# A change to a kernel

A Trainium2 kernel in raw Bass. Each change is traced through the code before it is run; then its result is given, and at the end why.

## The inputs

From the reference program:

~~~python
D_MODEL = 1024
BATCH = 1
SEQ = 256
DEPTH = 1
PLE_DIM = 256
BRANCH_WIDTH = D_MODEL // 2
N_BRANCH = 3
FOX_HEAD_DIM = 64
FOX_HEADS = BRANCH_WIDTH // FOX_HEAD_DIM
FOX_WIDTH = FOX_HEADS * FOX_HEAD_DIM
FOX_BLOCK = 128
SC_WIDTH = BRANCH_WIDTH
SC_KERNEL = 3
DN_HEAD_DIM = 128
DN_HEADS = BRANCH_WIDTH // DN_HEAD_DIM
DN_WIDTH = DN_HEADS * DN_HEAD_DIM
DN_CONV = 4
DN_CHUNK = 64
D_FF = 128 * ((8 * D_MODEL // 3 + 127) // 128)
FFN_CONV = 3
EPS = 1e-6
IN_SIZES = (3 * FOX_WIDTH, FOX_HEADS, 3 * SC_WIDTH, 3 * DN_WIDTH, DN_HEADS, DN_HEADS, DN_WIDTH, N_BRANCH * D_MODEL)
IN_WIDTH = sum(IN_SIZES)
DEPTH_2 = 2
CHUNK = 64
N_EVEN = (DEPTH_2 + 1) // 2
N_ODD = DEPTH_2 // 2
RMS_EPS = 1e-6
DIFF_HEADS = 4
DIFF_HEAD_DIM = 64
DIFF_V_DIM = 2 * DIFF_HEAD_DIM
DIFF_WIDTH = DIFF_HEADS * DIFF_V_DIM
Q_BLOCK = 128
POOL_WINDOWS = (2, 4, 8, 16)
POOL_GROUPS = len(POOL_WINDOWS)
POOL_WIDTH = D_MODEL // 2
POOL_GROUP_DIM = POOL_WIDTH // POOL_GROUPS
GLA_HEADS = 4
def setup_inputs(seed=0):
    out = dict(first_inputs(seed))
    for name, value in second_inputs(seed + 1).items():
        if name != "x":
            out[name + "_2"] = value
    return out
def setup_inputs(seed=0):
    import zlib
    import numpy as np
    out = dict(_drawn_inputs(seed))
    spreads = {}
    factors = {'fox_q_gain': 8.0,
     'fox_k_gain': 8.0,
     'dn_norm_gain': 6.541,
     'g_ffn': 3.455,
     'g_ple': 200.0,
     'norm_ffn_2': 2.971,
     'norm_final_2': 22.958,
     'ab_lambda_2': 5.118,
     'ab_subln_2': 31.518,
     'gla_b_gk_2': 3.81,
     'gla_norm_2': 200.0,
     'pool_scale_2': 6.47}
    for name, (base, spread) in spreads.items():
        noise = np.random.default_rng([zlib.crc32(name.encode()), seed]).standard_normal(out[name].shape)
        drawn = base * np.exp(spread * noise) if base else spread * noise
        out[name] = jnp.asarray(drawn.astype(out[name].dtype))
    for name, factor in factors.items():
        out[name] = (out[name] * factor).astype(out[name].dtype)
    return out
~~~

## The kernel

This version passes the check below. Parts that the changes do not touch are left out, as marked.

~~~python
import math
from contextlib import ExitStack
import concourse.bass as bass
from concourse import mybir
P = 128
ALU = mybir.AluOpType
ACT = mybir.ActivationFunctionType
AX = mybir.AxisListType
F32 = mybir.dt.float32
F32R = mybir.dt.float32r
UNIT = 2048
RAW = 3
# ... lines 13 to 17 left out
def build(nc, a):
    T, D = a["x"].shape[1:]
    TT = T // P
    KD = D // P
    FH, FD = a["b_fox_f"].shape[1], a["fox_q_gain"].shape[1]
# ... lines 23 to 32 left out
    NCH = T // CH
# ... lines 34 to 47 left out
    NSM = FH + 2 * DH
# ... lines 49 to 52 left out
    def add(kind, src, act, needs, groups, **more):
        free = [(g, taken[g]) for g in groups if more.get("first", True)]
        units.append(dict(kind=kind, src=src, act=act, needs=needs, free=free, **more))
# ... lines 56 to 60 left out
        before = [u for u in units if u["kind"] in "CB"]
        bank = 5 if before and before[-1]["kind"] == "C" and before[-1]["bank"] == 4 else 4
# ... lines 63 to 65 left out
    def units_t(w, c0, act, g, needs):
        return [add("T", rows_by_tile(w, 512 * h, 512, c0, 512), act, needs, [f"g{g}"], bank=2 * g,
# ... lines 68 to 76 left out
    def product(u, *then):
        order.append(("mm", u, 0))
        flush()
        order.append(("mm", u, 1))
# ... lines 81 to 85 left out
    def weave(fill, mixed):
        pending = []
        halves_ = [(u, part, then) for u, *then in fill for part in range(2)]
        scale, credit, done = len(halves_) / sum(n for n, _ in mixed), 0.0, 0
        def put(u, part, then):
            order.append(("mm", u, part))
# ... lines 92 to 109 left out
        for n, s in mixed:
# ... lines 111 to 137 left out
    step("norm", 0, [("x_in0", 16), ("x_in1", 16)])
    h_ready = [("norm_lo", KD)]
    for j in range(3):
        us = units_t(w_in, o_fox + 512 * j, "h", j % 2, h_ready)
        product(us[0])
        product(us[1], ("fox_qkv", j, us[-1], after(f"g{j % 2}")))
        if j == 0:
            step("load_params")
    flush()
    step("params")
    fill = []
    convs = {}
    for e in range(3 * DW // 256):
        u = unit_c(w_in, o_dn + 256 * e, "h", h_ready)
        convs["dn", e] = len(convs)
        fill.append((u, ("dn", e, convs["dn", e], u)))
    for e in range(BT // 2):
        for part in (1, 2, 0):
            u = unit_c(w_in, o_sc + part * SW + 256 * e, "h", h_ready)
# ... lines 157 to 163 stand in the diff
    def branch(n, g, need):
        bank, groups = (4, ["c4", "c5"]) if n < NB - 1 else (2 * g, [f"g{g}"])
        u = unit_b(a["w_branch"][0][n], 512 * g, "a", BT * n, [(need, 2)], bank, groups)
        return (u, ("merge", n, g, 0, u), ("merge", n, g, 1, u))
    fill = []
    for e in range(DW // 256):
        u = unit_c(w_in, o_z + 256 * e, "h", h_ready)
        fill.append((u, ("z", e, u)))
    products = {1: (0, 0), 3: (0, 1), 5: (1, 0), 8: (1, 1)}
    for e in range(NB * D // 256):
        if e == 8:
            early = len(fill)
        u = unit_c(w_in, o_gate + 256 * e, "h", h_ready)
        fill.append((u, ("gate", e, u)))
        if e in products:
            fill.append(branch(*products[e], ("fox_lo", "sc_lo")[products[e][0]]))
    mixed = [(0, ("dn_square",)), (0, ("dn_cum",)), (2, ("dn_unit",)), (1, ("dn_scale",))]
    for t in range(TT):
        mixed += [(4 if t == 0 else 1, ("dn_tok", t)), (1, ("dn_decay", t)), (1, ("dn_kk", t)), (2, ("dn_x0", t))]
    for l in range(1, 6):
        mixed += [(0.5, ("dn_y", 0, l)), (0, ("dn_y", 1, l)), (0.5, ("dn_z", 0, l)), (0, ("dn_z", 1, l))]
    mixed += [(1, ("dn_sol", 0)), (0, ("dn_sol", 1))]
    weave(fill[:early], mixed)
    mixed = []
    for c in range(NCH):
        mixed += [(1, ("dn_new", c)), (1, ("dn_state", c))]
        if c % 2:
            mixed += [(0, ("dn_sum", c // 2))]
    mixed += [(0, ("dn_out", 0)), (3, ("dn_out", 1))]
    weave(fill[early:], mixed)
# ... lines 194 to 207 left out
    step("norm", 1, [after("g0"), after("g1")])
    downs = {}
    NF = UPT // 2
    for c in range(NF + 1):
        if c < NF:
            for part in range(2):
                u = unit_c(a["w_up"][0], DFF * part + 256 * c, "h", [("norm_lo", 2 * KD)])
# ... lines 215 to 231 left out
    step("norm", 2, [after("g0"), after("g1")])
    u = out_product(a["w_ple_gate"][0], "h", [("norm_lo", 3 * KD)])
# ... lines 234 to 236 left out
    step("norm", 3, [("ple_added", t + 1) for t in range(TT)])
    h_ready = [("norm_lo", 4 * KD)]
# ... lines 239 to 248 left out
    mixed = list(attention(1))
    flush()
    weave(fill[:2], mixed[:7])
    weave(fill[2:], mixed[7:])
# ... lines 253 to 264 left out
    def squared_relu_part(i, norm):
        step("norm", norm, [after("g0"), after("g1")])
        n, rows_of = DFF2 // 256, {}
        for c in range(n + 1):
            if c < n:
                u = unit_c(a["ffn_w1_2"][i], 256 * c, "h", [("norm_lo", (norm + 1) * KD)])
# ... lines 271 to 286 left out
    step("norm", 5, [after("g0"), after("g1")])
    h_ready = [("norm_lo", 6 * KD)]
# ... lines 289 to 301 left out
    mixed = [(1, ("gla_pairs", 0))]
    for l in range(6):
        mixed += [(0, ("gla_arg", l)), (1, ("gla_mask", l)), (0, ("gla_mul", l)), (1, ("gla_pairs", l + 1))]
    mixed += [(0, ("gla_decay",)), (0.5, ("gla_mask", 6)), (0, ("gla_k",)), (1, ("gla_ktok",))]
    weave(fill, mixed)
# ... lines 307 to 316 left out
    step("mm", us[0], 0)
    step("mm", us[0], 1)
# ... lines 319 to 326 left out
    for s, nxt in ((i, order[i:]) for i, s in enumerate(order) if s[0] == "norm"):
        fresh[next(n[1] for n in nxt if n[0] == "mm")] = order[s][1]
# ... lines 329 to 331 left out
    with ctx:
# ... lines 333 to 335 left out
        def sem(name):
            if name not in sems:
                sems[name] = ctx.enter_context(nc.semaphore(name))
            return sems[name]
# ... lines 340 to 342 left out
        hhi = sb("hhi", [P, KD, T], F32R)
        hlo = sb("hlo", [P, KD, T], F32R)
        ahi = sb("ahi", [P, 3 * BT, T], F32R)
        alo = sb("alo", [P, 3 * BT, T], F32R)
        xs = sb("xs", [P, TT, D])
        x = sb("xres", [P, TT, D])
        ps = ctx.enter_context(nc.psum_tensor("ps", [P, 8, 512], F32))
        ident = sb("ident", [P, P])
# ... lines 351 to 359 left out
        bias16 = sb("bias16", [P, NSM])
        alog = sb("alog", [P, DH])
        SMALL = KD * (NSM + GR)
# ... lines 363 to 365 left out
        zz = sb("zz", [P, 4, TT, NSM])
        eps = sb("eps", [P, 1])
        warm = sb("warm", [P, 1])
        gcol0 = sb("gcol0", [P, KD])
        beta = sb("beta", [P, TT, DH])
        gg = sb("gg", [P, TT, DH])
        gx = sb("gx", [P, TT, 2, DH])
        gcol = sb("gcol", [P, TT, DH])
        gt = sb("gt", [P, TT, DH, 2])
        nmax = sb("nmax", [P, 2, 4])
        rsum = sb("rsum", [P, 2, 4])
        lamw = sb("lamw", [P, 8])
        conv = sb("conv", [P, 2, 2, PAD + T])
        cy = sb("cy", [P, 2, 2, T])
        diag = cy[:, 0, 0, :].rearrange("p (t n) -> p t n", t=TT)
        ARENA = nc.sbuf_bytes_remaining // 4 - 16
        arena = sb("arena", [P, ARENA])
        def view(base, n):
            assert base + n <= ARENA, (base, n, ARENA)
            return arena[:, base:base + n]
        def tiles(ap):
            return ap.rearrange("p (c t) -> p c t", t=T)
        def by(ap, n):
# ... lines 389 to 394 stand in the diff
        dnT = tiles(view(0, 3072))
        kcT = dnT[:, 2 * DH:3 * DH, :]
        gates = tiles(view(3072, 6144))
        fqkv = view(3072, 3072).rearrange("p (t n) -> p t n", t=TT)
        fT = tiles(view(6144, 2048))
        S2 = view(8192, 1024).rearrange("p (b n) -> p b n", b=2)
        PT2 = view(9216, 1024).rearrange("p (b n) -> p b n", b=2)
        fcum = view(10240, 2048).rearrange("p (t h j) -> p t h j", t=TT, h=FH)
        fbias = xs[:, :, :].rearrange("p t n -> p (t n)").rearrange("p (h j) -> p h j", h=FH)
        dsq = view(10240, 2048)
        kdec, rhsk, vb, qkT = [view(9216 + 1024 * i, 1024).rearrange("p (t h d) -> p t h d", t=TT, h=DH)
                               for i in range(4)]
        late_gates = [view(7168 + 512 * i, 512) for i in range(4)]
        own_ = [view(13312 + 512 * i, 512) for i in range(4)]
        DT = by(own_[3], DH)
        flat = [cy[:, i, :, :].rearrange("p a t -> p (a t)") for i in range(2)]
        X, XT, LT, Bl, Y = [[by(one, DH), by(two, DH)] for one, two in
                            zip(own_[0:3] + flat, late_gates + [own_[3]])]
        zT = xs[:, 0, :].rearrange("p (c t) -> p c t", t=T)
        S = by(xs[:, 1, 0:512], DH)
        EG = [by(xs[:, 1, 512:1024], DH), S]
        mg = gates[:, 0:KD, :]
# ... lines 417 to 425 left out
        pu, p1, p2, p3, p4 = [view(6656 + 1088 * i, 4 * (W0 + T)).rearrange("p (g t) -> p g t", g=4)
# ... lines 427 to 448 left out
        gy = view(6144, 1024).rearrange("p (c t) -> p c t", c=KD)
# ... lines 450 to 457 left out
        param("g_ffn", as_rows(a["g_ffn"][0], "(k p) -> k p"), 0, KD)
        param("g_ple", as_rows(a["g_ple"][0], "(k p) -> k p"), 0, KD)
        param("norm_mix", as_rows(a["norm_mix_2"], "i (k p) -> (i k) p"), 0, 2 * KD)
        param("norm_ffn", as_rows(a["norm_ffn_2"], "i (k p) -> (i k) p"), 0, 2 * KD)
        param("gla_norm", as_rows(a["gla_norm_2"][0], "h (k p) -> (h k) p"), 0, KD)
# ... lines 463 to 478 left out
        gains = [None, ("g_ffn", 0), ("g_ple", 0), ("norm_mix", 0), ("norm_ffn", 0),
                 ("norm_mix", KD), ("norm_ffn", KD)]
# ... lines 481 to 488 left out
        att = [dict(q=fT[:, 0:4, :], k=fT[:, 4:8, :], S=S2, PT=PT2), dict(q=qkf[:, 0:4, :], k=qkf[:, 4:8, :], S=S2b, PT=PT2b)]
# ... lines 490 to 510 left out
        def _(pool):
# ... lines 512 to 516 left out
            then(pool.memset(ident[:, :], 0.0))
            then(pool.affine_select(out=ident[:, :], in_=ident[:, :], compare_op=ALU.not_equal, fill=1.0,
# ... lines 519 to 521 left out
            made["ident"] = n[0]
# ... lines 523 to 553 left out
            E_ = W0 + T
# ... lines 555 to 564 left out
            for g, w in enumerate(POOLS):
                pool.tensor_tensor(pfix[:, g, :], sums[g][:, g, W0:W0 + 16], inv[:, g, :], ALU.mult)
                chained(pool.tensor_scalar(pr[:, g, 16:T], sums[g][:, g, W0 + 16:E_], 1.0 / w, None, ALU.mult))
            pool.tensor_tensor(pr[:, :, 16:T], pr[:, :, 16:T], pu[:, :, W0 + 16:E_], ALU.subtract)
            pool.tensor_tensor(pr[:, :, 0:16], pfix, pu[:, :, W0:W0 + 16], ALU.subtract).then_inc(sem("pool_r"), 1)
        @block.scalar
        def _(act):
# ... lines 572 to 585 left out
            def split_high(u):
# ... lines 587 to 589 left out
                act.activation(whi[:, u % SPLIT, :], raw[:, u % RAW, :], ACT.Copy).then_inc(sem("hi_done"), 1)
            def load_params():
# ... lines 592 to 603 left out
                act.dma_start(bias16[:, FH + DH:NSM], a["dn_dt_bias"][0].partition_broadcast(P))\
# ... lines 605 to 608 left out
                act.dma_start(wsm[0][:, :, 0:FH], rows_by_tile(w_in, 0, D, o_f, FH)).then_inc(sem("params_in"), 16)
                act.dma_start(wsm[0][:, :, FH:NSM], rows_by_tile(w_in, 0, D, o_b, 2 * DH)).then_inc(sem("params_in"), 16)
            def norm(i, waits):
# ... lines 612 to 615 left out
                    act.activation(ss[:, t, 0:1], ss[:, t, 0:1], ACT.Sqrt, scale=1.0 / D, bias=eps[:, :])\
                       .then_inc(sem("root_out"), 1)
                if i == 0:
                    split_high(0)
                for k in range(KD):
                    act.wait_ge(sem("norm_turned"), KD // 2 * i + k // 2 + 1)
                    if i == 0 and k == 0:
                        act.wait_ge(sem("gcol0_done"), 1)
                    act.activation(hhi[:, k, :], ps[:, bank0[i] + k // 2, (k % 2) * T:(k % 2 + 1) * T], ACT.Copy,
                                   scale=gain(i, k)).then_inc(sem("norm_hi"), 1)
                if i == 0:
                    split_high(1)
                if i == 4:
                    act.dma_start(bgk, a["gla_b_gk_2"]).then_inc(sem("gla_par"), 16)
                    act.dma_start(wgu, a["gla_w_gk_up_2"][0]).then_inc(sem("gla_par"), 16)
            def params():
                act.wait_ge(sem("constants"), made["all"])
                act.wait_ge(sem("params_in"), 16 * n_par)
# ... lines 634 to 643 stand in the diff
            def fox_qkv(j, u, freed):
                act.wait_ge(sem("unit_done"), u + 1)
                g = j % 2
                for t in range(TT):
                    ins = act.activation(fqkv[:, t, 512 * j:512 * (j + 1)], ps[:, 2 * g + t, :], ACT.Copy)
                ins.then_inc(sem(f"g{g}"), 1)
            def sc(e, part, j, u):
                act.wait_ge(sem("unit_done"), u + 1)
                out = cy[:, e % 2, :, :]
                if part == 1:
                    act.activation(out, tiles(ps[:, units[u]["bank"], :]), ACT.Copy).then_inc(took(u)[0], 1)
                if part == 0:
                    act.wait_ge(*took(u))
                    act.activation(ahi[:, BT + 2 * e:BT + 2 * e + 2, :], out, ACT.Copy).then_inc(sem("sc_hi"), 1)
            def conv_copy(j, u):
                act.wait_ge(sem("unit_done"), u + 1)
                if j >= 2:
                    act.wait_ge(sem("conv_read"), j - 1)
                act.activation(conv[:, j % 2, :, PAD:PAD + T], tiles(ps[:, units[u]["bank"], :]), ACT.Copy)\
                   .then_inc(took(u)[0], 1)
            def dn(e, j, u):
                conv_copy(j, u)
            def fox_turn(t):
                for b in range(2):
                    act.wait_ge(sem("fox_turned"), 2 * t + b + 1)
                    act.activation(fT[:, 4 * b:4 * b + 4, t * P:(t + 1) * P], by(ps[:, 2 * t + b, :], 4), ACT.Copy,
                                   scale=col("fox_gain", b)).then_inc(sem("fox_T"), 1)
            def fox_cum(t):
                for b in range(2):
                    act.wait_ge(sem("fox_cummed"), 2 * t + b + 1)
                    act.activation(fbias[:, 4 * b:4 * b + 4, t * P:(t + 1) * P], by(ps[:, 2 * t + b, :], 4), ACT.Copy,
# ... lines 675 to 684 left out
            def att_turn(w, g):
# ... lines 686 to 689 left out
                act.activation(att[w]["PT"][:, g % 2, 0:k], ps[:, 6 + g % 2, 0:k], ACT.Copy)\
                   .then_inc(sem(f"att{w}_PT"), 1)
            def fox_out():
                act.wait_ge(sem("att0_used"), 6)
                for b in range(2):
                    act.activation(ahi[:, 2 * b:2 * b + 2, :], tiles(ps[:, b, :]), ACT.Copy)\
# ... lines 696 to 698 left out
                act.activation(zT[:, 2 * e:2 * e + 2, :], tiles(ps[:, units[u]["bank"], :]), ACT.Silu)\
# ... lines 700 to 702 left out
                act.activation(gates[:, 2 * e:2 * e + 2, :], tiles(ps[:, units[u]["bank"], :]), ACT.Sigmoid)\
# ... lines 704 to 712 left out
            def dn_x0(t):
                act.wait_ge(sem("dn_x0_turned"), t + 1)
                act.activation(X[t], by(ps[:, 6, :], DH), ACT.Copy).then_inc(sem("dn_X"), 1)
            def dn_y(t, l):
                act.wait_ge(sem("dn_BX"), 2 * (l - 1) + t + 1)
                act.activation(Y[t], by(ps[:, 7 - t, :], DH), ACT.Copy).then_inc(sem("dn_Y"), 1)
            def dn_sol(t):
                act.wait_ge(sem("dn_solved"), 2 * t + 2)
                act.activation(kcT[:, :, t * P:(t + 1) * P], by(ps[:, 7, :], DH), ACT.Copy)\
# ... lines 722 to 730 left out
            def dn_out(t):
                act.wait_ge(sem("dn_y2"), t + 1)
                act.activation(ahi[:, 2 * BT:3 * BT, t * P:(t + 1) * P], XT[0], ACT.Copy).then_inc(sem("dn_hi"), 1)
            def merge(n_, g, b, u):
                if n_ == NB - 1:
                    s = slice(4 * g + 2 * b, 4 * g + 2 * b + 2)
                    act.wait_ge(sem("merged"), 2 * g + b + 1)
                    act.activation(hhi[:, s, :], mg[:, s, :], ACT.Copy).then_inc(sem("merged_hi"), 1)
            def up(c, part, u):
                conv_copy(len(convs) + 2 * c + part, u)
            def glu(c, down):
# ... lines 742 to 747 left out
                act.activation(ahi[:, s:s + 2, :], cy[:, 1, :, :], ACT.Copy).then_inc(sem("glu_hi"), 1)
# ... lines 749 to 755 left out
            def ple_p():
                act.wait_ge(sem("p_turned"), 1)
                act.activation(ahi[:, 4:6, :], tiles(ps[:, 6, :]), ACT.Copy).then_inc(sem("ple_hi"), 1)
            def ab_qk(e, u):
                act.wait_ge(sem("unit_done"), u + 1)
                act.wait_ge(sem("ple_added"), TT)
                act.activation(qkf[:, 2 * e:2 * e + 2, :], tiles(ps[:, units[u]["bank"], :]), ACT.Copy,
# ... lines 763 to 766 left out
            def ab_v(u):
                act.wait_ge(sem("unit_done"), u + 1)
                for t in range(TT):
                    ins = act.activation(vtok[:, t, :], ps[:, t, :], ACT.Copy)
                ins.then_inc(sem("g0"), 1)
            def pool_u(e, u):
                act.wait_ge(sem("unit_done"), u + 1)
                act.wait_ge(sem("pool_zero"), 1)
                act.activation(pu[:, 2 * e:2 * e + 2, W0:W0 + T], tiles(ps[:, units[u]["bank"], :]), ACT.Copy)\
# ... lines 776 to 779 left out
            def pool_mm():
                act.wait_ge(sem("pool_y"), 1)
                act.activation(ahi[:, 4:8, :], pr, ACT.Copy).then_inc(sem("pool_hi"), 1)
# ... lines 783 to 785 left out
            def ab_turn(b):
                act.wait_ge(sem("ab_oturned"), b + 1)
                act.activation(ahi[:, 0:4, b * P:(b + 1) * P], by(ps[:, 6 + b, :], 4), ACT.Copy,
# ... lines 789 to 793 left out
                act.activation(cy[:, i % 2, :, :], tiles(ps[:, units[u]["bank"], :]), ACT.Relu)\
                   .then_inc(took(u)[0], 1)
            def relu2_split(i, c, down):
# ... lines 797 to 800 left out
                act.activation(ahi[:, s:s + 2, :], cy[:, i % 2, :, :], ACT.Copy).then_inc(sem("relu2_hi"), 1)
            def gla_low():
                act.wait_ge(sem("gla_lowed"), 1)
                act.activation(gkT[0:GR, :], ps[0:GR, 6, 0:T], ACT.Copy).then_inc(sem("gla_gkT"), 1)
# ... lines 805 to 809 left out
            def gla_qk(e, u):
                act.wait_ge(sem("unit_done"), u + 1)
                act.activation(gqT[:, 2 * e:2 * e + 2, :], tiles(ps[:, units[u]["bank"], :]), ACT.Copy,
                               scale=(GK // GH) ** -0.5 if e < GK // 256 else 1.0).then_inc(took(u)[0], 1)
            def gla_cum():
                for b in range(2):
                    act.wait_ge(sem("gla_cummed"), b + 1)
                    act.activation(bcum[:, 2 * b:2 * b + 2, :], tiles(ps[:, 6 + b, :]), ACT.Copy,
# ... lines 818 to 825 left out
            def gla_ktok():
                for b in range(2):
                    act.wait_ge(sem("gla_kturned"), b + 1)
                    act.activation(kdt[:, 4 * b:4 * b + 4, :], by(ps[:, 6 + b, :], 4), ACT.Copy)\
                       .then_inc(sem("gla_kdt"), 1)
            def gla_v(u):
                for t in range(TT):
                    act.wait_ge(sem("half_done") if t == 0 else sem("unit_done"), u + 1)
                    act.activation(vg[:, t, :].rearrange("p (b n) -> p b n", b=2), ps[:, 2 * t:2 * t + 2, :],
                                   ACT.Copy).then_inc(sem(f"g{t}"), 1)
            def gla_g(e, u):
                act.wait_ge(sem("unit_done"), u + 1)
                act.activation(sgT[:, 2 * e:2 * e + 2, :], tiles(ps[:, units[u]["bank"], :]), ACT.Silu)\
# ... lines 839 to 843 left out
            def gla_turn(t):
                for b in range(2):
                    act.wait_ge(sem("gla_y"), 2 * t + b + 1)
                    act.activation(ahi[:, 4 * b:4 * b + 4, t * P:(t + 1) * P], gy[:, 4 * b:4 * b + 4, :],
                                   ACT.Copy).then_inc(sem("gla_hi"), 1)
# ... lines 849 to 852 left out
                    act.wait_ge(sem(waits[t][0]), waits[t][1])
                    square_sums([(xs[:, t, :], x[:, t, :], ss[:, t, 0:1])])
                    act.activation(ss[:, t, 0:1], ss[:, t, 0:1], ACT.Sqrt, scale=1.0 / D, bias=eps[:, :])\
                       .then_inc(sem("root_out"), 1)
            def fox_norm():
                for g, v in fox_taken:
                    act.wait_ge(sem(g), v)
                act.activation(xs[:, :, 0:2 * FW], fqkv[:, :, 0:2 * FW], ACT.Square).then_inc(sem("fox_sq"), 1)
                root(ss[:, :, :], 1.0 / FD)
            def dn_silu():
                act.wait_ge(sem("conv_read"), 3 * DW // 256)
                for i in range(3):
                    part = dnT[:, DH * i:DH * (i + 1), :]
                    act.activation(part, part, ACT.Silu).then_inc(sem("dn_silu"), 1)
                for i in range(2):
                    act.wait_ge(sem("dn_silu"), i + 1)
                    act.activation(tiles(dsq[:, 1024 * i:1024 * (i + 1)]), dnT[:, DH * i:DH * (i + 1), :], ACT.Square)\
                       .then_inc(sem("dn_sq"), 1)
            def dn_unit():
# ... lines 872 to 878 stand in the diff
                         dn_sol=dn_sol, dn_out=dn_out, merge=merge, up=up, ple_gate=ple_gate, ple_p=ple_p,
                         ab_qk=ab_qk, ab_v=ab_v, pool_u=pool_u, lam=lam, pool_mm=pool_mm,
                         relu2=relu2, gla_low=gla_low, gla_gate=gla_gate, gla_qk=gla_qk, gla_cum=gla_cum,
                         gla_arg=gla_arg, gla_decay=gla_decay, gla_ktok=gla_ktok, gla_v=gla_v,
                         gla_g=gla_g, gla_sum=gla_sum, gla_turn=gla_turn, final=final, fox_norm=fox_norm,
                         dn_silu=dn_silu, dn_unit=dn_unit, dn_sum=dn_sum, ab_sum=ab_sum, ab_turn=ab_turn)
            parts["mm"] = lambda u, part: split_high(u + LEAD) if part == 0 and u + LEAD < NU else None
            act.dma_start(grow[:, :], a["g_mix"][0].rearrange("(k p) -> k p", p=P)).then_inc(sem("gmix_in"), 16)
            act.wait_ge(sem("constants"), made["ident"])
            for s in order:
                if s[0] in parts:
                    parts[s[0]](*s[1:])
        @block.vector
        def _(dve):
            n = [0]
            def link(ins):
                n[0] += 1
                ins.then_inc(sem("dve_own"), 1)
                dve.wait_ge(sem("dve_own"), n[0])
# ... lines 898 to 913 left out
            def norm(i, waits):
                for t in range(TT):
                    root(ss[:, t, 0:1])
                    dve.tensor_scalar(diag[:, t, :], ident[:, :], ss[:, t, 0:1], None, ALU.mult)\
                       .then_inc(sem("norm_diag"), 1)
                if i == 0:
                    dve.wait_ge(sem("gmix_turned"), 1)
                    dve.tensor_copy(gcol0[:, :], ps[:, 0, 0:KD]).then_inc(sem("gcol0_done"), 1)
                    dve.wait_ge(sem("gcol0_done"), 1)
                    split_low(0)
                for k in range(KD):
                    dve.wait_ge(sem("norm_hi"), KD * i + (k | 1) + 1)
                    dve.scalar_tensor_tensor(out=hlo[:, k, :], in0=ps[:, bank0[i] + k // 2, (k % 2) * T:(k % 2 + 1) * T],
                                             scalar=gain(i, k), in1=hhi[:, k, :].bitcast(F32),
                                             op0=ALU.mult, op1=ALU.subtract).then_inc(sem("norm_lo"), 1)
                if i == 0:
                    split_low(1)
            def params():
                dve.wait_ge(sem("constants"), made["all"])
                dve.wait_ge(sem("small_hi"), 1)
                dve.tensor_tensor(smlo[:, :], smraw, smhi[:, :].bitcast(F32), ALU.subtract).then_inc(sem("small_lo"), 1)
                dve.wait_ge(sem("colp_turned"), 1)
                own(dve.tensor_copy(colp[:, :, :].rearrange("p b n -> p (b n)"), ps[:, 7, 0:3 * P]), "colp_done", 1)
# ... lines 937 to 951 stand in the diff
                link(dve.reciprocal(zz[:, 3], zz[:, 3]))
                link(dve.tensor_tensor(zz[:, 1], zz[:, 1], zz[:, 3], ALU.mult))
                link(dve.tensor_tensor(zz[:, 2], zz[:, 2], zz[:, 1], ALU.subtract))
                link(dve.scalar_tensor_tensor(out=gg[:, :, :], in0=zz[:, 0, :, FH + DH:NSM], scalar=0.0,
                                              in1=zz[:, 2, :, FH + DH:NSM], op0=ALU.max, op1=ALU.add))
                link(dve.scalar_tensor_tensor(out=gg[:, :, :], in0=gg[:, :, :], scalar=-1.0,
                                              in1=wide(alog[:, :].unsqueeze(1), [TT, DH]),
                                              op0=ALU.mult, op1=ALU.mult))
                own(dve.scalar_tensor_tensor(out=zz[:, 3], in0=zz[:, 0], scalar=0.0, in1=zz[:, 2],
                                             op0=ALU.min, op1=ALU.subtract), "small_lsg", 1)
                for t in range(TT):
                    dve.tensor_tensor(fcum[:, t], wide(tri[:, :].unsqueeze(1), [FH, P]),
                                      wide(zz[:, 3, t, 0:FH].unsqueeze(2), [FH, P]), ALU.mult)\
                       .then_inc(sem("fox_f"), 1)
            def sc(e, part, j, u):
                out = cy[:, e % 2, :, :]
                if part == 2:
                    dve.wait_ge(sem("unit_done"), u + 1)
                    dve.wait_ge(*took(u - 1))
                    own(dve.tensor_tensor(conv[:, j % 2, :, PAD:PAD + T], tiles(ps[:, units[u]["bank"], :]), out,
# ... lines 972 to 975 left out
                    own(dve.tensor_tensor(out, tiles(ps[:, units[u]["bank"], :]), out, ALU.mult), *took_name(u))
# ... lines 977 to 983 left out
            def taps(name, width, per_tap, tile0, j, out):
                for i in range(width - 1, -1, -1):
                    lag = width - 1 - i
                    for q in range(2):
                        src = conv[:, j % 2, q, PAD - lag:PAD - lag + T]
# ... lines 989 to 997 left out
            def taps_ffn(tile0, j, out):
                for i in range(2, -1, -1):
                    for q in range(2):
                        src = conv[:, j % 2, q, PAD - 2 + i:PAD - 2 + i + T]
# ... lines 1002 to 1010 left out
            def dn(e, j, u):
                dve.wait_ge(*took(u))
                taps("dn_conv", 4, 3 * BT, 2 * e, j, dnT[:, 2 * e:2 * e + 2, :])
            def fox_norm():
# ... lines 1015 to 1072 left out
            def dn_unit():
                root(ss[:, 0, :])
                for i in range(2):
                    dve.tensor_tensor(by(dsq[:, 1024 * i:1024 * (i + 1)], 8), wide(ident[:, :].unsqueeze(1), [8, P]),
                                      wide(ss[:, 0, 8 * i:8 * i + 8].unsqueeze(2), [8, P]), ALU.mult)\
                       .then_inc(sem("dn_dd"), 1)
            def dn_scale():
                q, k = dnT[:, 0:DH, :], dnT[:, DH:2 * DH, :]
                for i, (part, s) in enumerate(((q, DV ** -0.5), (k, 1.0))):
                    dve.wait_ge(sem("dn_bc"), 2 * i + 2)
                    two = ps[:, 2 * i:2 * i + 2, :].rearrange("p b (c t) -> p (b c) t", t=T)
# ... lines 1084 to 1103 left out
            def dn_decay(t):
                dve.tensor_tensor(X[t], wide(tri64[:, :].unsqueeze(1), [DH, P]),
                                  wide(gg[:, t, :].unsqueeze(2), [DH, P]), ALU.mult).then_inc(sem("dn_gb"), 1)
                dve.tensor_tensor(XT[t], wide(ident[:, :].unsqueeze(1), [DH, P]),
# ... lines 1108 to 1122 left out
            def dn_x0(t):
                link(dve.tensor_tensor(Bl[t], LT[t], wide(lev[:, 0, :].unsqueeze(1), [DH, P]), ALU.mult))
                dve.tensor_tensor(XT[t], wide(ident[:, :].unsqueeze(1), [DH, P]), Bl[t], ALU.subtract)\
# ... lines 1126 to 1175 left out
            def merge(n_, g, b, u):
# ... lines 1177 to 1180 left out
                gate_ = gates[:, KD * n_ + s:KD * n_ + s + 2, :]
                ins = dve.tensor_tensor(gate_, tiles(ps[:, units[u]["bank"] + b, :]), gate_, ALU.mult)
# ... lines 1183 to 1195 left out
            def merge_lo(i):
                dve.wait_ge(sem("merged_hi"), i + 1)
                s = slice(2 * i, 2 * i + 2)
                dve.tensor_tensor(hlo[:, s, :], mg[:, s, :], hhi[:, s, :].bitcast(F32), ALU.subtract)\
# ... lines 1200 to 1270 left out
            def gla_mask(l):
                dve.wait_ge(sem("gla_paired"), 2 * l + 2)
                two = ps[:, 6:8, :].rearrange("p b (g i) -> p (b g) i", i=P)
                mask = ident[:, :] if l == 0 else lev[:, l - 1, :]
# ... lines 1275 to 1280 left out
            def gla_arg(l):
# ... lines 1282 to 1287 left out
                m = GH * T // (2 * s)
# ... lines 1289 to 1326 left out
                        dve.wait_ge(*ready)
                for b in range(2):
                    dve.wait_ge(sem("gla_oturned"), 2 * t + b + 1)
                    for i in range(4 * b, 4 * b + 4):
                        ins = dve.scalar_tensor_tensor(out=gy[:, i, :], in0=by(ps[:, 6 - 2 * t + b, :], 4)[:, i % 4, :],
                                                       scalar=col("gla_norm", i),
                                                       in1=sgT[:, i, t * P:(t + 1) * P],
                                                       op0=ALU.mult, op1=ALU.mult)
                    own(ins, "gla_y", 2 * t + b + 1)
                for b in range(2):
                    dve.wait_ge(sem("gla_hi"), 2 * t + b + 1)
                    s = (slice(None), slice(4 * b, 4 * b + 4), slice(t * P, (t + 1) * P))
                    own(dve.tensor_tensor(alo[s], gy[:, 4 * b:4 * b + 4, :], ahi[s].bitcast(F32), ALU.subtract),
                        "gla_lo", 2 * t + b + 1)
            def final(waits):
                dve.wait_ge(sem("nfin_in"), 16)
                for t in range(TT):
                    root(ss[:, t, 0:1])
                    dve.scalar_tensor_tensor(out=xs[:, t, :], in0=x[:, t, :], scalar=ss[:, t, 0:1], in1=nfin,
# ... lines 1346 to 1352 stand in the diff
                         dn_decay=dn_decay, dn_kk=dn_kk, dn_x0=dn_x0, dn_y=dn_y, dn_z=dn_z, dn_sol=dn_sol,
                         dn_new=dn_new, dn_state=dn_state, dn_out=dn_out, merge=merge, merge_lo=merge_lo, resid=resid, up=up,
                         ple_p=ple_p, ple_x=ple_x, ab_qk=ab_qk, lam=lam, pool_mm=pool_mm,
                         relu2=relu2, gla_gate=gla_gate, gla_mask=gla_mask, gla_mul=gla_mul,
                         gla_k=gla_k, gla_arg=gla_arg, gla_decay=gla_decay, gla_chunk=gla_chunk,
                         final=final)
            parts["mm"] = lambda u, part: split_low(u + LEAD) if part == 1 and u + LEAD < NU else None
            dve.wait_ge(sem("constants"), made["ident"])
            for s in order:
                if s[0] in parts:
                    parts[s[0]](*s[1:])
        @block.tensor
        def _(pe):
            def mm(u, part):
                w = units[u]
                s = u % SPLIT
                if part == 0:
                    pe.wait_ge(sem("lo_done"), u + 1)
                    if u not in fresh:
# ... lines 1372 to 1377 left out
                free = w["free"] if w["kind"] == "T" else w["free"][part:part + 1]
# ... lines 1379 to 1381 left out
                hi, lo = (hhi, hlo) if w["act"] == "h" else (ahi, alo)
                k0 = w.get("k0", 0)
                def normed(k):
                    if first and u in fresh:
                        pe.wait_ge(sem("norm_lo"), KD * fresh[u] + k + 1)
                if w["kind"] in "CB":
                    nk, width = (KD, 256) if w["kind"] == "C" else (4, 512)
                    n = width // P // 2
                    for ct in range(part * n, part * n + n):
                        out = ps[:, w["bank"] + ct // 2, (ct % 2) * T:(ct % 2 + 1) * T]
# ... lines 1392 to 1398 left out
                else:
                    nk, banks = (4, [(w.get("bank", 0) + part, 0)]) if w["kind"] == "T" else \
                        (2, [(2 * part + b, b) for b in range(2)])
                    width = 512 if w["kind"] == "T" else D
                    for bank, b in banks:
                        out = ps[:, bank, :]
                        for k in range(nk):
                            at = k * width + 512 * b
                            wh, wl = whi[:, s, at:at + 512], wlo[:, s, at:at + 512]
                            xh = hi[:, k0 + k, part * P:(part + 1) * P]
                            xl = lo[:, k0 + k, part * P:(part + 1) * P]
# ... lines 1410 to 1412 left out
                            pe.matmul(out, xh, wh, start=start, stop=False)
                            pe.matmul(out, xh, wl, start=False, stop=False)
                            ins = pe.matmul(out, xl, wh, start=False, stop=stop)
                ins.then_inc(sem("half_done") if part == 0 else sem("unit_done"), 1)
            def norm(i, waits):
                if i == 0:
                    pe.wait_ge(sem("gmix_in"), 16)
                    pe.transpose(ps[:, 0, 0:KD], grow[:, :], ident[0:KD, 0:KD]).then_inc(sem("gmix_turned"), 1)
                for t in range(TT):
                    pe.wait_ge(sem("norm_diag"), TT * i + t + 1)
                    for k in range(KD):
                        at = (k % 2) * T + t * P
                        ins = pe.matmul(ps[:, bank0[i] + k // 2, at:at + P], x[:, t, k * P:(k + 1) * P], diag[:, t, :],
                                        start=True, stop=True)
                        if t == TT - 1 and k % 2:
                            ins.then_inc(sem("norm_turned"), 1)
            def params():
                pe.wait_ge(sem("params_in"), 16 * n_par)
                for b in range(3):
                    ins = pe.transpose(ps[:, 7, b * P:(b + 1) * P], rows[:, b, :], ident[:, :])
                ins.then_inc(sem("colp_turned"), 1)
# ... lines 1434 to 1446 stand in the diff
                for b in range(2):
                    for c in range(4):
                        at = FW * b + c * P
                        ins = pe.transpose(ps[:, 2 * t + b, c * P:(c + 1) * P], fqkv[:, t, at:at + P], ident[:, :])
                    ins.then_inc(sem("fox_turned"), 1)
            def fox_cum(t):
                pe.wait_ge(sem("fox_f"), TT)
                pe.wait_ge(sem("fox_T"), 4)
                for b in range(2):
                    out = by(ps[:, 2 * t + b, :], 4)
                    if t:
                        lf = zz[:, 3, 0, 4 * b:4 * b + 4].unsqueeze(2).to_broadcast([P, 4, P])
                        pe.matmul(out, ones[:, :], lf, start=True, stop=False)
                    pe.matmul(out, ones[:, :], fcum[:, t, 4 * b:4 * b + 4, :], start=t == 0, stop=True)\
                      .then_inc(sem("fox_cummed"), 1)
            def att_scores(w, g):
                b, maps = groups[g]
                width = P * (b + 1)
# ... lines 1465 to 1480 left out
            def att_turn(w, g):
                pe.wait_ge(sem(f"att{w}_p"), g + 1)
                for i, (at, _, _) in enumerate(turned(w, g)):
                    ins = pe.transpose(ps[:, 6 + g % 2, i * P:(i + 1) * P], att[w]["S"][:, g % 2, at:at + P],
                                       ident[:, :])
                ins.then_inc(sem(f"att{w}_turned"), 1)
            def att_values(w, g):
# ... lines 1488 to 1494 left out
                for i, (_, f, kt) in enumerate(turned(w, g)):
                    pT = att[w]["PT"][:, g % 2, i * P:(i + 1) * P]
                    if w == 0:
                        at = (f // 2 % 2) * T + b * P
# ... lines 1499 to 1523 left out
            def dn_tok(t):
                pe.wait_ge(sem("dn_qk"), 2)
                for j, c0 in enumerate((DH, 2 * DH)):
                    for h in range(DH):
                        ins = pe.transpose(ps[:, 2 * t + j, h * P:(h + 1) * P], dnT[:, c0 + h, t * P:(t + 1) * P],
                                           ident[:, :])
# ... lines 1530 to 1547 left out
            def dn_x0(t):
                pe.wait_ge(sem("dn_x0"), t + 1)
                pe.wait_ge(sem("dn_edt"), t + 1)
                for h in range(DH):
                    ins = pe.transpose(ps[:, 6, h * P:(h + 1) * P], XT[t][:, h, :], ident[:, :])
# ... lines 1553 to 1608 left out
            def dn_out(t):
# ... lines 1610 to 1613 left out
                for h in range(DH):
                    ins = pe.transpose(ps[:, 6, h * P:(h + 1) * P], rhsk[:, t, h, :], ident[:, :])
                ins.then_inc(sem("dn_oturned"), 1)
            def ple_p():
                pe.wait_ge(sem("p_in"), 16)
                for k in range(2):
                    for t in range(TT):
                        at = k * T + t * P
                        ins = pe.transpose(ps[:, 6, at:at + P], ptok[:, t, k * P:(k + 1) * P], ident[:, :])
                ins.then_inc(sem("p_turned"), 1)
            def pool_mm():
                pe.wait_ge(sem("pool_r"), 1)
                pe.wait_ge(sem("pw_in"), 32)
                for g in range(4):
                    ins = pe.matmul(ps[:, 4 + g // 2, (g % 2) * T:(g % 2 + 1) * T], pw[:, g, :], pr[:, g, :],
                                    start=True, stop=True)
                ins.then_inc(sem("pool_mmed"), 1)
            def ab_turn(b):
                pe.wait_ge(sem("ab_onorm"), b + 1)
                pe.wait_ge(sem("att1_PT"), 6)
                for h in range(4):
                    ins = pe.transpose(ps[:, 6 + b, h * P:(h + 1) * P], ob[:, b, h, :], ident[:, :])
                ins.then_inc(sem("ab_oturned"), 1)
            def gla_low():
                pe.wait_ge(sem("norm_lo"), 6 * KD)
                out = ps[0:GR, 6, 0:T]
                for k in range(KD):
                    pe.matmul(out, wlow[1][:, k, :], hhi[:, k, :], start=k == 0, stop=False)
                    pe.matmul(out, wlow[1][:, k, :], hlo[:, k, :], start=False, stop=False)
                    ins = pe.matmul(out, wlow[2][:, k, :], hhi[:, k, :], start=False, stop=k == KD - 1)
# ... lines 1644 to 1651 left out
            def gla_cum():
                pe.wait_ge(sem("gla_la"), 1)
                for b in range(2):
                    for h in (2 * b, 2 * b + 1):
                        for t in range(TT):
                            at = (h % 2) * T + t * P
# ... lines 1658 to 1675 left out
            def gla_ktok():
                pe.wait_ge(sem("gla_C"), 7)
                pe.wait_ge(sem("gla_took"), 7)
                for t in range(TT):
                    for h in range(GH):
                        ins = pe.transpose(ps[:, 6 + t, h * P:(h + 1) * P], Cl[:, h, t * P:(t + 1) * P], ident[:, :])
# ... lines 1682 to 1702 left out
                                            vg[own_, t, h * GV:(h + 1) * GV], start=True, stop=True)
                        ins.then_inc(sem("gla_supd"), 1)
            def gla_turn(t):
                pe.wait_ge(sem("gla_onorm"), t + 1)
                if t:
                    for ready in gla_g_ready:
                        pe.wait_ge(*ready)
                else:
                    pe.wait_ge(sem("gla_S"), NCH - 1)
                for b in range(2):
                    for i in range(4):
                        at = (4 * b + i) * P
                        h, d0 = at // GV, at % GV
                        ins = pe.transpose(ps[:, 6 - 2 * t + b, i * P:(i + 1) * P], og[t][:, h, d0:d0 + P], ident[:, :])
                    ins.then_inc(sem("gla_oturned"), 1)
            gla_g_ready = [took(s[2]) for s in order if s[0] == "gla_g"][-2:]
            ab_qk_ready = [took(s[2]) for s in order if s[0] == "ab_qk"][2:]
            ab_v_ready = [took(s[1] - 1) for s in order if s[0] == "ab_v"][0]
# ... lines 1721 to 1727 stand in the diff
                         dn_out=dn_out, dn_unit=dn_unit, ple_p=ple_p, pool_mm=pool_mm, ab_turn=ab_turn, gla_low=gla_low,
                         gla_gate=gla_gate, gla_cum=gla_cum, gla_pairs=gla_pairs, gla_ktok=gla_ktok,
                         gla_chunk=gla_chunk, gla_turn=gla_turn)
            pe.wait_ge(sem("constants"), made["ident"])
            for s in order:
                if s[0] == "params":
                    pe.wait_ge(sem("constants"), made["all"])
                if s[0] in parts:
                    parts[s[0]](*s[1:])
_INS = ["x", "p", "g_mix", "w_in", "b_fox_f", "fox_q_gain", "fox_k_gain", "sc_conv_w", "dn_conv_w", "dn_a_log",
        "dn_dt_bias", "dn_norm_gain", "w_branch", "w_o", "g_ffn", "w_up", "ffn_conv_w", "w_down", "g_ple",
        "w_ple_gate", "w_ple", "norm_mix_2", "norm_ffn_2", "norm_final_2", "ab_w_in_2", "ab_lambda_2",
        "ab_subln_2", "pool_w_2", "pool_scale_2", "ab_w_out_2", "gla_w_in_2", "gla_w_gk_up_2", "gla_b_gk_2",
        "gla_norm_2", "gla_w_out_2", "ffn_w1_2", "ffn_w2_2"]
def kernel(**inputs):
    import numpy as _np
    import concourse.bacc as _bacc
    from concourse import mybir as _mybir
# ... lines 1746 to 1757 left out
~~~

## The check

Each version is built for the chip and then run in the instruction-level simulator with its race detector on. The run must end, and the outputs must be finite and agree with the reference within bounds. A version can fail by a data race, a semaphore race, a deadlock, NaN or inf, wrong values, a read of memory that it has not written, or a refusal by the build. The simulator fills memory that was never written with NaN and refuses most reads of bytes that still belong to an earlier tile.

## Change 1, to the kernel above

~~~diff
--- before.py
+++ after.py
@@ -157,7 +157,7 @@
             if part == 1:
                 convs["sc", e] = len(convs)
             fill.append((u, ("sc", e, part, convs["sc", e], u)))
-    mixed = [(0, ("small",)), (1, ("fox_norm",)), (3, ("fox_turn", 0)), (0, ("fox_turn", 1)), (1, ("fox_cum", 0)),
+    mixed = [(0, ("small",)), (0, ("small_turn",)), (1, ("fox_norm",)), (3, ("fox_turn", 0)), (0, ("fox_turn", 1)), (1, ("fox_cum", 0)),
              (0, ("fox_cum", 1))]
     mixed += list(attention(0)) + [(0, ("dn_silu",)), (1, ("fox_out",))]
     weave(fill, mixed)
@@ -389,6 +389,7 @@
             return ap.rearrange("p (h i) -> p h i", h=n)
         rows = view(0, 3 * P).rearrange("p (b n) -> p b n", b=3)
         grow = view(3 * P, P)[0:KD, :]
+        smT = view(12288, T)[0:NSM, :]
         smraw = view(4 * P, SMALL)
         wsm, wlow = [[m[:, at:at + KD * n].rearrange("p (k n) -> p k n", k=KD) for m in (smraw, smhi[:, :], smlo[:, :])]
                      for at, n in ((0, NSM), (KD * NSM, GR))]
@@ -634,10 +635,13 @@
                 act.activation(smhi[:, :], smraw, ACT.Copy).then_inc(sem("small_hi"), 1)
                 act.wait_ge(sem("colp_done"), 3)
             def small():
+                act.wait_ge(sem("small_done"), 1)
+                act.activation(smT, ps[0:NSM, 7, 0:T], ACT.Copy).then_inc(sem("small_exp"), 1)
+            def small_turn():
                 act.wait_ge(sem("small_abs"), 1)
                 act.activation(zz[:, 1], zz[:, 1], ACT.Exp, scale=-1.0).then_inc(sem("small_exp"), 1)
                 act.activation(alog[:, :], alog[:, :], ACT.Exp).then_inc(sem("small_exp"), 1)
-                act.wait_ge(sem("small_exp"), 2)
+                act.wait_ge(sem("small_exp"), 3)
                 act.activation(zz[:, 2], zz[:, 1], ACT.Ln, bias=1.0).then_inc(sem("small_exp"), 1)
                 act.wait_ge(sem("small_lsg"), 1)
                 act.activation(beta[:, :, :], zz[:, 3, :, FH:FH + DH], ACT.Exp).then_inc(sem("small_exp"), 1)
@@ -872,7 +876,7 @@
                 act.wait_ge(sem("dn_ss"), 1)
                 act.activation(ss[:, 0, :], ps[:, 0, 0:16], ACT.Sqrt, bias=eps[:, :]).then_inc(sem("root_out"), 1)
             fox_taken = [s[3] for s in order if s[0] == "fox_qkv"]
-            parts = dict(norm=norm, params=params, small=small, fox_qkv=fox_qkv, sc=sc, dn=dn, fox_turn=fox_turn,
+            parts = dict(norm=norm, params=params, small=small, small_turn=small_turn, fox_qkv=fox_qkv, sc=sc, dn=dn, fox_turn=fox_turn,
                          load_params=load_params, glu=glu, relu2_split=relu2_split, ple_load=ple_load,
                          fox_cum=fox_cum, att_scores=att_scores, att_turn=att_turn, fox_out=fox_out, z=z,
                          gate=gate, dn_cum=dn_cum, dn_decay=dn_decay, dn_x0=dn_x0, dn_y=dn_y,
@@ -937,15 +941,15 @@
                 own(dve.tensor_scalar(col("fox_gain", 0), col("fox_gain", 0), FD ** -0.5, None, ALU.mult),
                     "colp_done", 2)
                 own(dve.tensor_scalar(col("subln", 0), col("subln", 0), 1.0 - LI, None, ALU.mult), "colp_done", 3)
-            def small():
+            def small_turn():
                 dve.wait_ge(sem("params_in"), 16 * n_par)
                 link(dve.memset(bias16[:, FH:FH + DH], 0.0))
-                dve.wait_ge(sem("small_done"), 1)
+                dve.wait_ge(sem("small_done"), 2)
                 link(dve.tensor_tensor(zz[:, 0], ps[:, 6, 0:TT * NSM].rearrange("p (t n) -> p t n", t=TT),
                                        wide(bias16[:, :].unsqueeze(1), [TT, NSM]), ALU.add))
                 dve.scalar_tensor_tensor(out=zz[:, 1], in0=zz[:, 0], scalar=-1.0, in1=zz[:, 0], op0=ALU.mult,
                                          op1=ALU.max).then_inc(sem("small_abs"), 1)
-                dve.wait_ge(sem("small_exp"), 3)
+                dve.wait_ge(sem("small_exp"), 4)
                 link(dve.tensor_scalar(zz[:, 3], zz[:, 1], 1.0, None, ALU.add))
                 link(dve.scalar_tensor_tensor(out=zz[:, 1], in0=zz[:, 3], scalar=-1.0, in1=zz[:, 1],
                                               op0=ALU.add, op1=ALU.subtract))
@@ -1346,7 +1350,7 @@
                                              op0=ALU.mult, op1=ALU.mult).then_inc(sem("final_x"), 1)
             gla_g_ready = [took(s[2]) for s in order if s[0] == "gla_g"][-2:]
             gla_qk_ready = [took(s[2]) for s in order if s[0] == "gla_qk"][2:]
-            parts = dict(norm=norm, params=params, small=small, sc=sc, dn=dn, fox_norm=fox_norm, dn_scale=dn_scale,
+            parts = dict(norm=norm, params=params, small_turn=small_turn, sc=sc, dn=dn, fox_norm=fox_norm, dn_scale=dn_scale,
                          dn_sum=dn_sum, ab_sum=ab_sum, ab_turn=ab_turn, gla_sum=gla_sum, gla_turn=gla_turn,
                          att_scores=att_scores, att_norm=att_norm, glu=glu, relu2_split=relu2_split,
                          fox_out=fox_out, dn_unit=dn_unit, dn_cum=dn_cum, dn_tok=dn_tok,
@@ -1434,13 +1438,16 @@
             def small():
                 pe.wait_ge(sem("norm_lo"), KD)
                 pe.wait_ge(sem("small_lo"), 1)
+                out = ps[0:NSM, 7, 0:T]
+                for k in range(KD):
+                    pe.matmul(out, wsm[1][:, k, :], hhi[:, k, :], start=k == 0, stop=False)
+                    pe.matmul(out, wsm[1][:, k, :], hlo[:, k, :], start=False, stop=False)
+                    ins = pe.matmul(out, wsm[2][:, k, :], hhi[:, k, :], start=False, stop=k == KD - 1)
+                ins.then_inc(sem("small_done"), 1)
+            def small_turn():
+                pe.wait_ge(sem("small_exp"), 1)
                 for t in range(TT):
-                    out = ps[:, 6, t * NSM:(t + 1) * NSM]
-                    for k in range(KD):
-                        xh, xl = hhi[:, k, t * P:(t + 1) * P], hlo[:, k, t * P:(t + 1) * P]
-                        pe.matmul(out, xh, wsm[1][:, k, :], start=k == 0, stop=False)
-                        pe.matmul(out, xh, wsm[2][:, k, :], start=False, stop=False)
-                        ins = pe.matmul(out, xl, wsm[1][:, k, :], start=False, stop=k == KD - 1)
+                    ins = pe.transpose(ps[:, 6, t * NSM:(t + 1) * NSM], smT[:, t * P:(t + 1) * P], ident[0:NSM, 0:NSM])
                 ins.then_inc(sem("small_done"), 1)
             def fox_turn(t):
                 pe.wait_ge(sem("fox_qk"), t + 1)
@@ -1721,7 +1728,7 @@
             gla_qk_ready = [took(s[2]) for s in order if s[0] == "gla_qk"][2:]
             v0 = [s[1] for s in order if s[0] == "gla_v"][0] - 3
             gla_v_ready = [(sem(g), v + 1) for g, v in units[v0]["free"]]
-            parts = dict(mm=mm, norm=norm, params=params, small=small, fox_turn=fox_turn, fox_cum=fox_cum,
+            parts = dict(mm=mm, norm=norm, params=params, small=small, small_turn=small_turn, fox_turn=fox_turn, fox_cum=fox_cum,
                          att_scores=att_scores, att_turn=att_turn, att_values=att_values,
                          dn_square=dn_square, dn_cum=dn_cum, dn_tok=dn_tok, dn_decay=dn_decay, dn_kk=dn_kk,
                          dn_x0=dn_x0, dn_y=dn_y, dn_z=dn_z, dn_sol=dn_sol, dn_new=dn_new, dn_state=dn_state,
~~~

### Trace

1. The diff, hunk by hunk.
- Order list: `("small_turn",)` with weight 0 follows `("small",)`.
- Arena: `smT = view(12288, T)[0:NSM, :]`, 256 words on NSM = 8 + 2·4 = 16 partitions.
- ACT: `small` now waits `small_done` 1, copies `ps[0:NSM, 7, 0:T]` to `smT` and increments `small_exp`. The old body becomes `small_turn`, its wait going from 2 to 3.
- ACT, DVE and PE `parts`: `small_turn` is registered. DVE drops `small`.
- DVE: body renamed, `small_done` 1 becomes 2, `small_exp` 3 becomes 4.
- PE: `small` writes bank 7, partitions 0-15, columns 0-255. `small_turn` waits `small_exp` 1 and transposes `smT` into bank 6, columns 0-15 and 16-31. Each increments `small_done` once.

2. Order list and dispatch. Each engine runs `if s[0] in parts`. PE and ACT have both steps, and DVE has only `small_turn`. The chain is: PE small (`small_done` 1), ACT small (`small_exp` 1), PE small_turn (`small_done` 2), DVE zz0 and abs (`small_abs` 1), ACT Exp twice (`small_exp` 2 and 3), Ln (4), DVE past `wait_ge(small_exp, 4)`. No engine waits on a later step of its own, so there is no cycle in the printed lines.

3. Can different increments meet these waits? PE waits `small_exp` 1. The next two increments both sit behind `wait_ge(sem("small_abs"), 1)` on ACT, and that needs DVE, which needs `small_done` 2, which PE gives only after its wait on 1. The first increment is therefore only the copy. ACT's wait for 3 needs smT's copy and both Exps. DVE's wait for 4 needs all of those and the Ln. These are sound.

4. `small_exp` gets a fifth increment, on the `beta` Exp, where it used to be the fourth. Does a later reader of `beta` wait on the value 4? The DVE readers of `beta` are in left-out lines, so this cannot be decided and carries no weight.

5. The new matmul. `wsm[1][:, k, :]` is [128, 16] stationary and `hhi[:, k, :]` is [128, 256] moving, so the output is [16, 256] fp32, 1024 bytes in one bank. Terms: k = 0 starts with high·high, then high·`hlo`, then `wsm[2]`·`hhi`. k = 3 has all starts False. k = 7 stops on its last product. These are the same three products as before with operands swapped, and the same 24 matmuls now cover both tiles. Values agree up to rounding.

6. The transposes. Input `smT[:, t*P:(t+1)*P]` is [16, 128] and the identity is `ident[0:16, 0:16]`, so the output is [128, 16] at columns 16t, the layout that DVE's `ps[:, 6, 0:TT * NSM]` view expects. The dtypes are 4-byte, so the pair-writing rule for narrow transposes is not involved. Partitions 0-15 of smT are written by ACT before `small_exp` 1. No unwritten row is read, because the slice stops at NSM.

7. The arena. smT takes 12288 to 12543. `fcum` ends at 12288, `own_` begins at 13312. `kdec, rhsk, vb, qkT` has its last view at 12288, so qkT covers smT. qkT belongs to the later delta-net steps. The PE read of smT precedes `small_done` 2, which DVE passes before it goes on. `dnT`, `fqkv`, `fT`, `S2` and `PT2` all lie below 10240. Overlap in the printed views closes.

8. Bank 6: the old code wrote the same 32 columns at this point in PE order, and the DVE read sits behind `small_done` 2. The PE write moves later only.

9. Bank 7: who used it last, and is that use finished? PE `params` transposes the parameter rows to `ps[:, 7, b * P:(b + 1) * P]` for b = 0, 1, 2, columns 0-383 on 128 partitions, then increments `colp_turned`. DVE `params` does, in this order:
- `wait_ge(sem("small_hi"), 1)`
- `tensor_tensor(smlo...)` then `small_lo` 1
- `wait_ge(sem("colp_turned"), 1)`
- `tensor_copy(colp..., ps[:, 7, 0:3 * P])` then `colp_done` 1.

The new PE `small` waits `norm_lo` KD = 8, long met since the fox products consumed it, and `small_lo` 1. `small_lo` is raised before the colp copy on DVE. Nothing in `small` waits `colp_done`.

10. Is there an indirect order? ACT waits `colp_done` 3 at the end of its `params`, but PE `small` waits on no ACT event after that. `small` is the first entry of `mixed`, with weight 0, directly after `step("params")`. The body of `weave` is partly left out, so could products come before it? A product waits `lo_done` u + 1, and DVE raises it at `split_low(u + LEAD)` while handling an earlier unit. The first LEAD fill units have theirs from steps ahead of `params`, so they do not force the colp copy either. A weight of 0 gives no credit for more. No ordering line appears.

11. A run by hand. PE: 3 transposes, `colp_turned` 1, wait `small_lo`. DVE: smlo subtraction ends, `small_lo` 1, next the 384-column copy out of bank 7. PE wakes on the same increment and its first start matmul writes bank 7, partitions 0-15, columns 0-255, while DVE reads columns 0-383 of all partitions. The overlap is 16 × 256 words. The PSUM page of the Trainium skill says a TensorE write and a VectorE read in one bank and quadrant at once raise a collision, with wrong data for the reader. The bytes here overlap too. In the old code `small` wrote bank 6, so the bare `small_lo` wait sufficed.

12. Is ACT's read of bank 7 ordered? It waits `small_done` 1, on the last matmul, and only later att steps write the bank. That one holds.

13. Weighing. Chain counts, shapes and arena hold on the printed lines. The fault is the move to bank 7 without an order against DVE's colp copy: a write after read between PE and DVE, adjacent in time on the natural schedule. Corrupted gains for some partitions would come only as a consequence, and the race detector should meet the race first. The `beta` count is an open, weaker concern. The forecast is a data race on PSUM bank 7.

Verdict before the run: it fails with a data race (chance of passing: 7 in 100).

### Result

The version failed with a data race.

~~~text
PsumBankConflict: PSUM bank conflict (core 0): PE WRITE(ps) and the earlier DVE READ(ps) both use PSUM bank 7, partitions 0-31, and nothing orders them: the earlier instruction is DVE instruction #23 and engine PE is only synchronized with DVE instructions through #22.
Prior Instruction I-2030 : DVE TensorCopy wait:S[colp_turned]>=1 out=[dt.float32@colp_set:[[384, 128], [1, 384]]] in=[dt.float32@ps_set+3584:[[4096, 128], [1, 384]]]  update:S[colp_done]++1
Current Instruction I-3958 :  PE Matmult wait:S[small_lo]>=1 out=[dt.float32@ps_set+3584:[[4096, 16], [1, 256]]] in=[dt.float32r@hhi_set:[[2048, 128], [1, 256]], dt.float32r@smhi_set:[[256, 128], [1, 16]]] start_tensor_calc=True stop_tensor_calc=False tile_size=(128, 32) tile_position=(0, 0) 
~~~

## Trying a fix

Steps 9 to 11 found it: PE's matmul waits only `small_lo`, while DVE #23 still reads bank 7 for `colp`; PE is synchronized through #22, the `smlo` subtraction. PE `small` must also wait `colp_done`, at 3, the value ACT's `params` already uses.

~~~diff
--- before.py
+++ after.py
@@ -1439,4 +1439,5 @@
                 pe.wait_ge(sem("norm_lo"), KD)
                 pe.wait_ge(sem("small_lo"), 1)
+                pe.wait_ge(sem("colp_done"), 3)
                 out = ps[0:NSM, 7, 0:T]
                 for k in range(KD):
~~~

The copy out of bank 7 raises `colp_done` to 1 and the two scalings raise it to 3, so the new matmul follows the read. DVE `params` needs only `small_hi` and PE's earlier `colp_turned`, so no cycle forms. The open risk is a left-out reader of `beta` that still waits `small_exp` 4, or a left-out view over `smT`; both weigh little, since the change shows no such line. Chance of passing: 86 in 100.

The patched version passed the check.

The run confirms that the added wait cures the fault, with the change kept; the patched version was not run on a chip. Value 3 orders more than needed: by the printed order, `colp_done` 1 already covers the read, so "must" is too strong for that value: the wait also takes in two scalings that come after the read. The forecast's "needs only" is false: DVE `params` also has `dve.wait_ge(sem("constants"), made["all"])`. The patched run ended, so no cycle formed.

## Why change 1 failed

Two engines' accesses to one PSUM bank in the same 32-partition quadrant need an order; the message states it, and the PSUM page of the Trainium skill gives it per bank and quadrant. Before the change `small` wrote bank 6, which the `colp` copy does not read. By that page, overlap on a chip raises `PSUM_COLLISION` and mostly gives the reader wrong data. How often it would strike was not run.

The trace in hindsight. The forecast before the first run was right, and steps 9 to 11 decided it.

Step 12 is false in "only later att steps write the bank": `gla_ktok` also writes it, through `ps[:, 6 + t, ...]` at t = 1. ACT's copy raises `small_exp` to 1, and PE waits for that in `small_turn` before it reaches the att steps and `gla_ktok`, so the closing of ACT's read stands.

Step 10 rested partly on left-out lines of `weave` and on the unprinted value of LEAD. The message settles its conclusion.

Step 4 left open the fifth `small_exp` increment, formerly the fourth. The patched version keeps it and passed, so the check found no fault there. Step 7's reuse of `smT` bytes by `qkT` is likewise kept and passed.

To carry over. When a PSUM result is moved to another bank, find the last earlier access by every other engine to that bank in the quadrants written, and check that the writer's waits cover it, directly or through other waits. Check in the same way that their next accesses wait for the writer. A semaphore raised by an engine one instruction before its access, as `small_lo` was before the `colp` copy, does not by itself cover that access.
